# A change to a kernel

A Trainium2 kernel in raw Bass. Each change is traced through the code before it is run; then its result is given, and at the end why.

## The inputs

From the reference program:

~~~python
D_MODEL = 1024
BATCH = 1
SEQ = 256
DEPTH = 2
N_A_LAYERS = DEPTH // 2
N_B_LAYERS = DEPTH - N_A_LAYERS
D_FF = 2816
RWKV_HEAD = 64
RWKV_HEADS = D_MODEL // RWKV_HEAD
LORA_DECAY = 64
LORA_AAA = 64
LORA_GATE = 160
RWKV_LN_EPS = 64e-5
N_SHIFT_MIX = 6
DIFF_HEAD = 64
DIFF_HEADS = D_MODEL // (2 * DIFF_HEAD)
DIFF_V_HEAD = 2 * DIFF_HEAD
Q_BLOCK = 128
NORM_EPS = 1e-6
SUBLN_EPS = 1e-5
DEPTH_2 = 1
CHUNK = 64
HEAD_DIM = 64
RMS_EPS = 1e-6
NEG_INF = -1e30
SWA_Q_HEADS = 8
SWA_KV_HEADS = 2
SWA_GROUP = SWA_Q_HEADS // SWA_KV_HEADS
SWA_WINDOW = 128
SWA_WINDOW_CHUNKS = SWA_WINDOW // CHUNK
SWA_KEYS = (SWA_WINDOW_CHUNKS + 1) * CHUNK
SWA_WIDTH = SWA_Q_HEADS * HEAD_DIM
SWA_KV_WIDTH = SWA_KV_HEADS * HEAD_DIM
SB_HEADS = 8
SB_WIDTH = SB_HEADS * HEAD_DIM
SB_BLOCK = 128
N_BRANCHES = 2
IN_WIDTH = SWA_WIDTH + 2 * SWA_KV_WIDTH + 3 * SB_WIDTH + N_BRANCHES * D_MODEL
PEER_HEADS = 8
PEER_N_KEYS = 128
PEER_N_EXPERTS = PEER_N_KEYS * PEER_N_KEYS
PEER_QUERY_DIM = 256
def setup_inputs(seed=0):
    out = dict(first_inputs(seed))
    for name, value in second_inputs(seed + 1).items():
        if name != "x":
            out[name + "_2"] = value
    return out
def setup_inputs(seed=0):
    import zlib
    import numpy as np
    out = dict(_drawn_inputs(seed))
    spreads = {}
    factors = {'mix_norm': 2.719,
     'rwkv_w1': 4.083,
     'rwkv_w2': 4.118,
     'rwkv_a0': 2.799,
     'rwkv_k_k': 5.094,
     'rwkv_k_a': 4.238,
     'rwkv_ln_g': 4.64,
     'rwkv_ln_b': 3.757,
     'kv_norm': 3.61,
     'k_norm': 4.727,
     'diff_q_norm': 4.956,
     'diff_subln': 5.141,
     'mix_norm_gain_2': 3.862,
     'gate_bias_2': 2.985,
     'swa_q_gain_2': 8.0,
     'swa_k_gain_2': 8.0,
     'swa_sinks_2': 6.143,
     'ffn_norm_gain_2': 15.98}
    for name, (base, spread) in spreads.items():
        noise = np.random.default_rng([zlib.crc32(name.encode()), seed]).standard_normal(out[name].shape)
        drawn = base * np.exp(spread * noise) if base else spread * noise
        out[name] = jnp.asarray(drawn.astype(out[name].dtype))
    for name, factor in factors.items():
        out[name] = (out[name] * factor).astype(out[name].dtype)
    return out
~~~

## The kernel

This version passes the check below. Parts that the changes do not touch are left out, as marked.

~~~python
import math
from contextlib import ExitStack
import numpy as np
import concourse.bass as bass
import concourse.mybir as mybir
from concourse.alu_op_type import AluOpType as ALU
F32 = mybir.dt.float32
F32R = mybir.dt.float32r
U32 = mybir.dt.uint32
BF16 = mybir.dt.bfloat16
ACT = mybir.ActivationFunctionType
AX = mybir.AxisListType
P = 128
T = 256
TB = T // P
D = 1024
KC = D // P
FF = 2816
FC = FF // P
UNIT = 2048
TILE = 1024
RAW_SLOTS = 4
SLOTS = 3
BANK = 512
HEADS = 16
HD = 64
DH = 8
KEYS = 128
# ... lines 29 to 39 left out
FFN_TILES = 3 * FC
# ... lines 41 to 45 left out
    out, at = {}, 0
# ... lines 47 to 50 left out
FIRST, N_TILES = offsets(STAGES)
# ... lines 52 to 67 left out
    def mark(self, *keys, by=1):
        self.count += by
        for key in keys:
            self.values[key] = self.count
        return self.semaphore, by
    def at(self, key):
        return self.semaphore, self.values[key] if key in self.values else self.first_time()
# ... lines 75 to 87 left out
def across(ap, n):
    return ap.unsqueeze(1).to_broadcast([P, n, ap.shape[1]])
def by_head(ap, width=HD):
    return ap.rearrange("p (h i) -> p h i", i=width)
def col(k, name, n=0, size=KC):
    a = COL_AT[name][0] + n * size
    return k.cols[:, a:a + size]
# ... lines 95 to 108 left out
def load_tile(k, n):
    sync, slot = k.sync, n % RAW_SLOTS
    if n >= RAW_SLOTS:
        last = n - RAW_SLOTS
        sync.wait_ge(*(k.tile_used.at(last) if unsplit(last) else low_made(k, last)))
# ... lines 114 to 116 left out
def split_high(k, upto):
    scalar = k.scalar
    while k.high_at < min(upto, N_TILES):
        n = k.high_at
        if unsplit(n):
            k.high_at += 1
            continue
        scalar.wait_ge(*k.landed[n % RAW_SLOTS].at(n))
        if n >= SLOTS:
            scalar.wait_ge(*k.tile_used.at(n - SLOTS))
        scalar.activation(k.high[:, n % SLOTS, :], k.raw[:, n % RAW_SLOTS, :], ACT.Copy).then_inc(
            *k.tile_high_made.mark(n))
        k.high_at += 1
def split_low(k, upto):
    vector = k.vector
    while k.low_at < min(upto, N_TILES):
        n = k.low_at
        if not on_pool(n) and not unsplit(n):
            vector.wait_ge(*k.tile_high_made.at(n))
            vector.tensor_tensor(k.low[:, n % SLOTS, :], k.raw[:, n % RAW_SLOTS, :],
                                 k.high[:, n % SLOTS, :].bitcast(F32), ALU.subtract).then_inc(*k.tile_low_made.mark(n))
        k.low_at += 1
# ... lines 139 to 147 left out
def take(k):
    n = k.taken
    k.taken += 1
    k.tensor.wait_ge(*low_made(k, n))
    return n, (k.high[:, n % SLOTS, :], k.low[:, n % SLOTS, :])
# ... lines 153 to 157 left out
def bank(k, name, emptied, key):
    b = k.bank_order[k.bank_turn % len(k.bank_order)]
    k.bank_turn += 1
    if k.bank_emptied[b]:
        before, at = k.bank_emptied[b]
        k.tensor.wait_ge(*before.at(at))
# ... lines 164 to 169 stand in the diff
    return k.psum[:, k.bank_of.get(name, 0), :]
def products(k, out, still, moving, first, last):
    k.tensor.matmul(out, still[0], moving[0], start=first, stop=False)
    k.tensor.matmul(out, still[0], moving[1], start=False, stop=False)
    return k.tensor.matmul(out, still[1], moving[0], start=False, stop=last)
def part(pair, *index):
    return (pair[0][index], pair[1][index])
EVERY = slice(None)
def block(tb):
    return slice(tb * P, (tb + 1) * P)
def half_of(n):
    return slice(n * BANK, (n + 1) * BANK)
def feature_major(k, ps, src, ready=None, passed=None):
    n, pair = take(k)
    pair = tuple(t.rearrange("p (k n) -> p k n", k=KC) for t in pair)
# ... lines 185 to 187 left out
        ins = products(k, ps, part(pair, EVERY, c, EVERY), part(src, EVERY, c, EVERY), c == 0, c == KC - 1)
        if passed:
            passed(c, ins)
    ins.then_inc(*k.tile_used.mark(n))
    return n
def feature_major_side_by_side(k, ps, both, ready=None):
# ... lines 194 to 200 left out
        ins = k.tensor.matmul(ps, high[:, c, :], both[:, c, :, :], start=(c == 0), stop=(c == KC - 1),
                              skip_group_check=True)
        if c == 0:
            k.tensor.matmul(ps[:, 0:T], low[:, c, :], both[:, c, 0, :], start=False, stop=False, skip_group_check=True)
    ins.then_inc(*k.tile_used.mark(n))
def tensor_features(k, stage, src, ready=None):
    first, end = FIRST[stage]
    for g in range((end - first) // 2):
        ps = bank(k, (stage, g), k.features_out, (stage, g))
# ... lines 210 to 212 left out
def tensor_tokens(k, stage, src, out, ready=None, chunks=KC, first=0, width=BANK, after={}):
    at, end = FIRST[stage]
    rows = TILE // width
    for g in range((end - at) * rows // chunks):
        ps = [bank(k, (stage, tb, g), out, (stage, tb, g)) for tb in range(TB)]
        for c0 in range(0, chunks, rows):
            n, pair = take(k)
            pair = tuple(t.rearrange("p (k n) -> p k n", k=rows) for t in pair)
            for tb in range(TB):
                for c in range(rows):
                    if ready:
                        ready(tb, first + c0 + c)
                    ins = products(k, ps[tb][:, 0:width], part(src, EVERY, first + c0 + c, block(tb)),
                                   part(pair, EVERY, c, EVERY), c0 + c == 0, c0 + c == chunks - 1)
                if tb == 0 and c0 + rows == chunks:
                    ins.then_inc(*k.bank_summed.mark((stage, tb, g)))
            ins.then_inc(*k.tile_used.mark(n))
        ready = None
        if g in after:
            after[g]()
def turn(k, ps, src, n=4):
    for c in range(n):
        ins = k.tensor.transpose(ps[:, c * P:(c + 1) * P], src[:, c * P:(c + 1) * P], k.ident)
# ... lines 236 to 239 left out
    after = NORMS[s]
    return k.x_loaded[tb].at("x") if after is None else k.x_updated.at((after, tb, half))
def scalar_norm(k, s, xn, whole, ahead, parts=True):
    scalar = k.scalar
    for tb in range(TB):
# ... lines 245 to 252 left out
    scalar.activation(xn[:, 1, :], k.x[:, 1, :], ACT.Copy, scale=k.small[:, 1:2]).then_inc(
        *k.scaled_by_scalar.mark((s, 1)))
    for tb in range(TB if parts else 0):
# ... lines 256 to 259 left out
def vector_norm(k, s, xn, whole, gain, ahead, parts=True):
    vector = k.vector
    for tb in range(TB):
# ... lines 263 to 271 left out
    def low(tb, half):
        chunks = slice(4 * half, 4 * half + 4)
        vector.wait_ge(*k.h_high_made.at((s, tb, half)))
        vector.tensor_tensor(k.hT[1][:, chunks, block(tb)], whole[:, chunks, block(tb)],
                             k.hT[0][:, chunks, block(tb)].bitcast(F32), ALU.subtract).then_inc(
                                 *k.h_low_made.mark((s, tb, half)))
    for i, (tb, half) in enumerate(pieces):
# ... lines 279 to 289 left out
    for tb in range(TB):
# ... lines 291 to 295 left out
    for tb in range(TB):
# ... lines 297 to 314 left out
def tensor_x(k, s):
    waits = [bool(e) and e[0] is k.x_updated and e[1][2] == 1 for e in k.bank_emptied]
    use_banks(k, sorted((4, 5, 6, 7, 0, 1, 2, 3), key=lambda b: waits[b]))
    for c in range(KC):
        ps = bank(k, ("x", s, c), k.h_low_made, (s, c))
        for tb in range(TB):
# ... lines 321 to 324 left out
def scalar_x(k, s, ahead, to=None):
    scalar, to = k.scalar, to or k.hT
    def squares(half):
        for tb in range(TB if s != "ffn10" else 0):
# ... lines 329 to 334 left out
    for c in range(KC):
        scalar.wait_ge(*k.x_turned.at((s, c)))
        scalar.activation(to[0][:, c, :], result(k, ("x", s, c))[:, 0:T], ACT.Copy, scale=gain_of(k, s, c)).then_inc(
# ... lines 338 to 347 left out
    for tb in range(TB if s != "ffn10" else 0):
# ... lines 349 to 356 left out
    for tb in range(TB):
        k.pool.wait_ge(*k.mean_made.at((s, tb)))
        k.pool.tensor_tensor(root(k, tb), root(k, tb), k.minus_half[:, 0:1], ALU.pow).then_inc(*k.root_made.mark((s, tb)))
def vector_diagonal(k, s, diagonal):
    for tb in range(TB):
        k.vector.wait_ge(*root_known(k, s, tb))
        k.vector.tensor_scalar(half_root(k, tb), root(k, tb), 0.5, None, ALU.mult)
        k.vector.tensor_scalar(diagonal[:, block(tb)], k.ident, root(k, tb), None, ALU.mult).then_inc(
            *k.root_spread.mark((s, "diagonal")))
def tensor_spread_root(k, s, ones, diagonal):
    ps = bank(k, (s, "root"), k.low_sum_out, (s, "root"))
# ... lines 368 to 372 left out
def x_by_feature(k, s):
    return lambda c: k.tensor.wait_ge(*k.h_low_made.at((s, c)))
def x_by_token(k, s):
    return lambda tb, c: tb or k.tensor.wait_ge(*k.h_low_made.at((s, c)))
def h_by_token(k, s):
    def ready(tb, c):
        if c % 4 == 0:
            k.tensor.wait_ge(*k.h_low_made.at((s, tb, c // 4)))
    return ready
def vector_add(k, stage, tile):
    vector = k.vector
    for g in range(2):
        split_low(k, tile(g) + SLOTS)
        for tb in range(TB):
            vector.wait_ge(*(k.tile_used.at(tile(g)) if tb else k.bank_summed.at((stage, tb, g))))
            xs = k.x[:, tb, half_of(g)]
            vector.tensor_tensor(xs, result(k, (stage, tb, g)), xs, ALU.add).then_inc(
                *k.x_updated.mark((stage, tb, g), (NAMED_AFTER[stage], tb, g)))
# ... lines 391 to 397 left out
        n, pair = take(k)
# ... lines 399 to 403 left out
        for tb, half in ((0, 0), (1, 0), (0, 1), (1, 1)):
# ... lines 405 to 418 left out
    for tb in range(TB):
# ... lines 420 to 449 left out
def vector_ffn(k, s):
# ... lines 451 to 477 left out
    last = base + FFN_TILES - 1
    split_low(k, last + SLOTS - 1)
    for tb, half in ((0, 0), (1, 0), (0, 1), (1, 1)):
# ... lines 481 to 484 left out
def rwkv_rooms(k):
# ... lines 486 to 489 left out
    r.update(
# ... lines 491 to 496 left out
        sums=late[:, 0, :], centred=late[:, 1, :], p_in=u(0), p_inv=u(14),
# ... lines 498 to 524 left out
def four(g, tb=0):
# ... lines 526 to 549 left out
def tensor_rwkv(k):
# ... lines 551 to 558 left out
        ps = bank(k, name, k.lora_hidden, name)
# ... lines 560 to 565 left out
    pair = (("lora_w", 3, slice(0, 64)), ("lora_a", 4, slice(64, P)))
    ps = [bank(k, name, k.lora_hidden, name) for name, _, _ in pair]
# ... lines 568 to 570 left out
        for i, (name, n, rows) in enumerate(pair):
# ... lines 572 to 578 left out
        ps = [bank(k, (name, c), k.lora_out, (name, c)) for name, _, _ in pair]
# ... lines 580 to 584 left out
    ps = bank(k, "norms", k.key_norm, "largest")
# ... lines 586 to 588 left out
        ins = tensor.matmul(ps[0:HEADS, 0:T], r["sel"][:, c, :], r["square"][:, c * T:(c + 1) * T], start=(c == 0),
                            stop=(c == KC - 1))
# ... lines 591 to 596 left out
    for tb in range(TB):
# ... lines 598 to 605 left out
        ps = bank(k, ("spread", c), k.key_normed, c)
# ... lines 607 to 611 left out
        ps = bank(k, ("w_r", g), k.scaled, ("r", g))
# ... lines 613 to 621 left out
    for g in range(2):
        if g:
            tensor_bonus(k)
        ps = [bank(k, ("w_v", tb, g), k.v_out, ("w_v", tb, g)) for tb in range(TB)]
        for c0 in range(0, KC, 2):
# ... lines 627 to 630 left out
            for tb in range(TB):
                for c in range(2):
                    still, last = values[:, c0 + c, block(tb)], c0 + c == KC - 1
# ... lines 634 to 644 left out
    ps = bank(k, "bonus", k.scaled, "bonus")
    tensor.wait_ge(*k.rk_made.at("rk"))
    tensor.wait_ge(*k.key_norm.at("bonus_sel"))
    for tb in range(TB):
# ... lines 649 to 655 left out
        for i, c0 in enumerate((0, 4)):
# ... lines 657 to 660 left out
def tensor_w_o(k):
    tensor, first = k.tensor, FIRST["w_o"][0]
# ... lines 663 to 670 left out
    for g in range(2):
        ps = [bank(k, ("w_o", tb, g), k.x_updated, ("w_o", tb, g)) for tb in range(TB)]
        for c0 in range(0, KC, 2):
            if (g, c0) not in early:
                n, pair = take(k)
                early[g, c0] = n, tuple(t.rearrange("p (k n) -> p k n", k=2) for t in pair)
                last = pass_tile(ps[0], early[g, c0][1], 0, c0)
# ... lines 678 to 690 left out
    ps = bank(k, ("turned y", tb, half), k.y_low_made, (tb, half))
# ... lines 692 to 696 left out
        ps = [bank(k, (kind, tb, 2 * gg + h), taken_out, (kind, tb, 2 * gg + h)) for h in range(2)]
# ... lines 698 to 709 left out
    for tb in range(TB):
        ps = [bank(k, ("X5", tb, beta), out[tb], ("X5", tb, beta)) for beta in range(2)]
# ... lines 712 to 719 left out
    for tb in range(TB):
        ps = [bank(k, ("TIT5", tb, beta), out[tb], ("TIT5", tb, beta)) for beta in range(2)]
# ... lines 722 to 742 left out
        ps = bank(k, ("X6", 0, half), out[0], ("X6", 0, half))
# ... lines 744 to 749 left out
        ps = bank(k, ("X6", 1, half), out[1], ("X6", 1, half)), bank(k, ("TIT6", 0, half), out[0], ("TIT6", 0, half))
# ... lines 751 to 758 left out
        ps = bank(k, ("TIT6", 1, half), out[1], ("TIT6", 1, half))
# ... lines 760 to 797 left out
    def add(ps, half, term, first=False, last=False):
# ... lines 799 to 808 left out
        ps = per_head("w", tb, half)
# ... lines 810 to 822 left out
        ps = per_head("y", tb, half)
# ... lines 824 to 833 left out
        ps = bank(k, "state", k.state_made, "S0")
# ... lines 835 to 900 left out
    more = [None, (3, 0), (3, 1), (4, 0), (4, 1), (5, 0), (5, 1), None]
# ... lines 902 to 919 left out
        ins = vector.tensor_tensor_scan(r["sums"][:, cols], r["keep"], r["sig"][:, cols], 0.0, ALU.mult, ALU.add)
    ins.then_inc(*k.decays.mark("sums"))
    vector.wait_ge(*k.decays.at("sums"))
    vector.tensor_copy(mid, blk(r["sums"])[:, :, P // 2 - 1])
    vector.tensor_copy(end, blk(r["sums"])[:, :, P - 1]).then_inc(*k.decays.mark("ends"))
# ... lines 925 to 951 left out
    vector.scalar_tensor_tensor(out=a_s[:, :, 0], in0=a_s[:, :, 0], scalar=-1.0, in1=r["first"], op0=ALU.mult, op1=ALU.mult)
# ... lines 953 to 957 left out
        cols, ps = half_of(g), result(k, ("w_r", g))
# ... lines 959 to 989 left out
        step = r["scratch"][:, 0:below * so_far].rearrange("p (i c) -> p i c", c=so_far)
# ... lines 991 to 1029 left out
    S0, ps = r["S0"], result(k, "state")
# ... lines 1031 to 1129 left out
def scalar_rwkv(k):
# ... lines 1131 to 1142 left out
    def evac_k(g):
        split_high(k, first_k + 2 * g + 1 + SLOTS)
        scalar.wait_ge(*k.tile_used.at(first_k + 2 * g + 1))
        ps = result(k, ("w_k", g))
        scalar.activation(r["kT"][:, 2 * g:2 * g + 2, :], ps.rearrange("p (c t) -> p c t", t=T), ACT.Copy)
        for i in range(2):
            c = 2 * g + i
            ins = scalar.activation(r["kk"][:, c, :], ps[:, i * T:(i + 1) * T], ACT.Identity,
                                    scale=col(k, "k_k")[:, c:c + 1])
# ... lines 1152 to 1181 left out
    for c in range(KC):
        ins = scalar.activation(r["rate"][:, c * T:(c + 1) * T], r["aT"][:, c, :], ACT.Identity,
                                scale=col(k, "k_a")[:, c:c + 1], bias=r["one_less_k_a"][:, c:c + 1])
# ... lines 1185 to 1189 left out
    for tb in range(TB):
# ... lines 1191 to 1197 left out
    scalar.activation(r["carry_scale"], r["carry_scale"], ACT.Exp, scale=-DECAY).then_inc(*k.decayed.mark("carry"))
    split_high(k, first_r + 4 + SLOTS)
    scalar.wait_ge(*k.scaled.at("k'"))
    for tb in range(TB):
# ... lines 1202 to 1206 left out
    for quarter in range(QUARTERS):
        if quarter == 2:
            split_high(k, first_r + 5 + SLOTS)
        rows = rows_of(quarter)
        ins = scalar.activation(r["diagonal"][rows, :, :], r["MT"][rows, :, rows], ACT.Copy)
    ins.then_inc(*k.mt_made.mark("diagonal"))
    for g in range(2):
        scalar.wait_ge(*k.tile_used.at(first_v + 4 * g + 3))
        for tb in range(TB):
            scalar.activation(r["v_tok"][:, tb, half_of(g)], result(k, ("w_v", tb, g)), ACT.Copy).then_inc(
                *k.v_out.mark(("w_v", tb, g)))
        if g == 0:
            scalar.wait_ge(*k.small_turned.at("TI"))
            for quarter in range(2):
                rows = rows_of(quarter)
# ... lines 1222 to 1277 left out
def pool_rwkv(k):
# ... lines 1279 to 1281 left out
    pool.wait_ge(*k.decays.at("sums"))
# ... lines 1283 to 1294 left out
    for quarter in (2, 3, 0, 1):
        rows = rows_of(quarter)
        pool.tensor_copy(r["TIT"][rows, :, rows], r["turned"][rows, :, :].rearrange("p i q -> p q i")).then_inc(
            *k.small_copied.mark("TIT"))
        pool.wait_ge(*k.small_copied.now())
    for tb in range(TB):
        pool_factors(k, tb)
    for tb in range(TB):
# ... lines 1303 to 1337 left out
def kv_rooms(k):
    r = k.room["kv"]
    scratch, shared = r["scratch"], r["shared"]
    r.update(whole=fm(scratch[:, 0, :]), xn=tm(scratch[:, 1, :]), k_tok=tm(scratch[:, 2, :]), square=scratch[:, 0, 0:BANK],
             kT=fm(shared[:, 0, :]), v_tok=tm(shared[:, 1, :]))
# ... lines 1343 to 1345 left out
def tensor_kv(k):
    r = k.room["kv"]
    tensor_x(k, "kv")
    def turn_keys(g):
        for tb in range(TB):
            ps = bank(k, ("keys", tb, g), k.keys_made, (tb, g))
            k.tensor.wait_ge(*k.keys_normed.at((tb, g)))
            turn(k, ps, r["piece"](tb, g)).then_inc(*k.keys_turned.mark((tb, g)))
    tensor_tokens(k, "w_kv", k.hT, k.kv_out, x_by_token(k, "kv"), after={2: lambda: turn_keys(0), 3: lambda: turn_keys(1)})
def scalar_kv(k):
    scalar, r, first = k.scalar, k.room["kv"], FIRST["w_kv"][0]
    scalar_x(k, "kv", first + SLOTS)
    for g in range(4):
        last = first + 4 * g + 3
        split_high(k, last + SLOTS)
        scalar.wait_ge(*k.tile_used.at(last))
        for tb in range(TB):
            dst = (r["k_tok"] if g < 2 else r["v_tok"])[:, tb, half_of(g % 2)]
            scalar.wait_ge(*root_known(k, "kv", tb))
            scalar.activation(dst, result(k, ("w_kv", tb, g)), ACT.Copy, scale=root(k, tb)).then_inc(
                *k.kv_out.mark(("w_kv", tb, g)))
def vector_kv(k):
    vector, r, first = k.vector, k.room["kv"], FIRST["w_kv"][0]
    vector_x(k, "kv", first + SLOTS)
    def sums(g):
        for tb in range(TB):
            vector.wait_ge(*k.kv_out.at(("w_kv", tb, g)))
            vector_square_sum(k, r["piece"](tb, g), 8, 1e-6, r["square"], r["ss"](tb, g), k.keys_summed, (tb, g))
    def scale(g):
        for tb in range(TB):
            vector_scale_heads(k, r["piece"](tb, g), r["ss"](tb, g), k.keys_root, (tb, g), k.keys_normed)
    def take_out(g):
        for tb in range(TB):
            vector.wait_ge(*k.keys_turned.at((tb, g)))
            vector.tensor_scalar(r["kT"][:, 4 * g:4 * g + 4, block(tb)],
                                 result(k, ("keys", tb, g)).rearrange("p (c t) -> p c t", t=P), col(k, "k_norm", 0, 1), 1.0,
                                 ALU.mult, ALU.mult).then_inc(*k.keys_made.mark((tb, g)))
    vector.wait_ge(*k.h_low_made.now())
# ... lines 1384 to 1393 left out
    split_low(k, first + 15 + SLOTS - 1)
# ... lines 1395 to 1399 left out
        for tb in range(TB):
            pool_root(k, r["ss"](tb, g), 8, k.keys_summed, (tb, g), k.keys_root)
def diff_rooms(k):
    r = k.room["diff"]
    u = lambda i: r["arena"][:, i, :]
    r.update(whole=fm(u(0)), xn=tm(u(1)), q_tok=tm(u(1)), o_tok=tm(u(1)), square=u(2)[:, 0:BANK], qT=fm(u(4)),
             turned=lambda n: u(9)[:, (n % 4) * BANK:(n % 4) * BANK + BANK], work=lambda n: u(5 + n % 4), lam=u(3)[:, 0:4 * HD],
             pairs=u(3)[:, BANK:BANK + 2 * HD], sums=k.small[:, 16:18], neg_lam=k.small[:, 18:19],
             subln=k.small[:, 19:20], stat=lambda n: k.small[:, 128 + 8 * (n % 4):136 + 8 * (n % 4)])
    r["piece"] = lambda tb, g: r["q_tok"][:, tb, half_of(g)]
    r["ss"] = lambda tb, g: k.small[:, 64 + 16 * tb + 8 * g:72 + 16 * tb + 8 * g]
    r["out_square"] = lambda tb: u(2)[:, half_of(tb)]
# ... lines 1412 to 1417 stand in the diff
def sync_diff(k):
    sync, r, A = k.sync, k.room["diff"], k.A
    sync.wait_ge(*k.tile_used.at(FIRST["ffn10"][1] - 1))
    a = CONST_AT["causal_dist"][0]
    sync.dma_start(r["dist"][:, :], A["consts"][:, a:a + 3 * P]).then_inc(*k.loaded["dist"].mark("dist", by=16))
    lam = A["lam"]
    sync.dma_start(r["lam"], bass.AP(lam.tensor, lam.offset, [[0, P], [1, lam.shape[1]]])).then_inc(
        *k.loaded["lam"].mark("lam", by=16))
def tensor_diff(k):
# ... lines 1427 to 1448 stand in the diff
        weights = r["work"](n)[:, 2 * T:2 * T + (qb + 1) * P]
        ps = bank(k, ("turned", n), k.turned_out, n)
        tensor.wait_ge(*k.weights_made.at(n))
        turn(k, ps, weights, qb + 1).then_inc(*k.weights_turned.mark(n))
    def values(n):
        h, qb = DIFF_UNITS[n]
        ps = bank(k, ("values", n), k.attended, n)
        tensor.wait_ge(*k.turned_out.at(n))
        for c in range(qb + 1):
            ins = tensor.matmul(ps[:, 0:P], r["turned"](n)[:, c * P:(c + 1) * P], shared["v_tok"][:, c, h * P:(h + 1) * P],
                                start=(c == 0), stop=(c == qb))
        ins.then_inc(*k.values_done.mark(n))
    def turn_out(half):
        for tb in range(TB):
# ... lines 1463 to 1497 stand in the diff
        for m in range(2):
            ins = scalar.activation(s[:, m, :], s[:, m, :], ACT.Exp, bias=st[:, m:m + 1], accum_out=st[:, 2 + m:3 + m])
        ins.then_inc(*k.softened.mark(n))
    def turned(n):
        h, qb = DIFF_UNITS[n]
        scalar.wait_ge(*k.weights_turned.at(n))
        scalar.activation(r["turned"](n)[:, 0:(qb + 1) * P], result(k, ("turned", n))[:, 0:(qb + 1) * P], ACT.Copy).then_inc(
            *k.turned_out.mark(n))
    def take_out(n):
        h, qb = DIFF_UNITS[n]
        scalar.wait_ge(*k.values_done.at(n))
        scalar.activation(r["o_tok"][:, qb, h * P:(h + 1) * P], result(k, ("values", n))[:, 0:P], ACT.Copy).then_inc(
            *k.attended.mark(n))
    def out_high(half):
        for tb in range(TB):
# ... lines 1513 to 1519 stand in the diff
        if 0 <= step - 4 < units:
# ... lines 1521 to 1531 stand in the diff
    lam, done = r["lam"].rearrange("p (a b i) -> p a b i", a=2, b=2), k.lam_steps
    pairs = r["pairs"].rearrange("p (a i) -> p a i", a=2)
    vector.wait_ge(*k.loaded["lam"].at("lam"))
    vector.tensor_tensor(pairs, lam[:, :, 0, :], lam[:, :, 1, :], ALU.mult).then_inc(*done.mark())
    vector.wait_ge(*done.now())
    vector.tensor_reduce(r["sums"], pairs, AX.X, ALU.add).then_inc(*done.mark("sums"))
    vector.tensor_scalar(r["subln"], col(k, "subln", 0, 1), 1.0 - LAM_INIT, None, ALU.mult).then_inc(*done.mark("subln"))
    def sums(g):
        for tb in range(TB):
            vector.wait_ge(*k.q_out.at(("diff_w_q", tb, g)))
            vector_square_sum(k, r["piece"](tb, g), 8, 1e-6, r["square"], r["ss"](tb, g), k.keys_summed, ("q", tb, g))
# ... lines 1543 to 1567 stand in the diff
        keys, slope = (qb + 1) * P, 2.0 ** (-8.0 * (h + 1) / DH)
        s, st = diff_scores(k, n), r["stat"](n)
# ... lines 1570 to 1579 stand in the diff
        h, qb = DIFF_UNITS[n]
        s, st, made = diff_scores(k, n), r["stat"](n), k.weights_made
        vector.wait_ge(*k.softened.at(n))
        vector.reciprocal(st[:, 4:6], st[:, 2:4]).then_inc(*made.mark())
# ... lines 1584 to 1586 left out
        vector.scalar_tensor_tensor(out=r["work"](n)[:, 2 * T:2 * T + (qb + 1) * P], in0=s[:, 0, :], scalar=st[:, 4:5],
                                    in1=s[:, 1, :], op0=ALU.mult, op1=ALU.add).then_inc(*made.mark(n))
    def out_norm(half):
        for tb in range(TB):
            vector.wait_ge(*k.attended.at(8 * half + 7))
            vector_square_sum(k, r["o_tok"][:, tb, half_of(half)], 4, 1e-5, r["out_square"](tb), r["out_ss"](tb, half),
                              k.out_summed, (tb, half), width=P)
    def out_scale(half):
        for tb in range(TB):
            vector_scale_heads(k, r["o_tok"][:, tb, half_of(half)], r["out_ss"](tb, half), k.out_root, (tb, half),
                               k.out_normed, width=P)
    def out_low(half):
        chunks = slice(4 * half, 4 * half + 4)
        for tb in range(TB):
            vector.wait_ge(*k.out_high_made.at((tb, half)))
            vector.scalar_tensor_tensor(out=k.hT[1][:, chunks, block(tb)],
# ... lines 1603 to 1624 stand in the diff
    for g in range(2):
        for tb in range(TB):
            pool_root(k, r["ss"](tb, g), 8, k.keys_summed, ("q", tb, g), k.keys_root)
    for half in range(2):
        for tb in range(TB):
# ... lines 1630 to 1634 left out
    r.update(window=m[:, 0:3 * P], before=m[:, 3 * P:6 * P], before_neg=m[:, 6 * P:9 * P], bias=u(0), sinks=k.small[:, 16:24],
             ones=u(9)[:, 0:P], diagonal=u(9)[:, P:P + T], root=u(9)[:, P + T:P + 2 * T], q_a=tm(u(1))[:, :, 0:BANK],
             kv_a=u(2)[:, 0:2 * T].rearrange("p (b c) -> p b c", b=TB),
             k_dup=u(2)[:, 2 * T:4 * T].rearrange("p (b g d i) -> p b g d i", b=TB, g=2, d=2),
             qbT=fm(u(3))[:, 0:4, :], kbT=fm(u(3))[:, 4:8, :], v_b=u(4)[:, 0:D].rearrange("p (b c) -> p b c", b=TB),
             gates=[u(5), u(6)], qaT=fm(u(7))[:, 0:4, :], kaT=fm(u(7))[:, 4:6, :], square=u(8)[:, 0:BANK],
# ... lines 1641 to 1647 left out
STICKS_AHEAD = 3
def mix2_units():
    sticks = [(c, qb, True) for c in range(4) for qb in range(TB)]
    windows = [(c, qb, False) for c in range(4) for qb in range(TB)]
    units = sticks[:STICKS_AHEAD]
# ... lines 1653 to 1659 left out
def mix2_area(k, n, area=0):
    keys = (MIX2_UNITS[n][1] + 1) * P
    return k.room["mix2"]["work"](n)[:, area * 2 * T:area * 2 * T + 2 * keys].rearrange("p (h k) -> p h k", h=2)
def sync_mix2(k):
    sync, r, A = k.sync, k.room["mix2"], k.A
    sync.wait_ge(*k.tile_used.at(FIRST["ffn11"][1] - 1))
# ... lines 1666 to 1671 left out
def tensor_mix2(k):
# ... lines 1673 to 1677 left out
    first = FIRST["in_qk_b"][0]
    for g in range(4):
        ps = bank(k, ("in_qk_b", g), k.features_out if g < 2 else k.ka_made, ("in_qk_b", g))
# ... lines 1681 to 1693 left out
        before, key = k.bank_emptied[b]
# ... lines 1695 to 1701 left out
    def scores(n):
        c, qb, stick = MIX2_UNITS[n]
        keys = (qb + 1) * P
        qT, kT, chunk = (r["qbT"], r["kbT"], c) if stick else (r["qaT"], r["kaT"], c // 2)
        ps = [bank(k, ("scores2", n, h), k.scores_out, (2, n, h)) for h in range(2)]
        for h in range(2):
            rows = slice(h * HD, (h + 1) * HD)
            ins = tensor.matmul(ps[h][:, 0:keys], qT[rows, c, block(qb)], kT[rows, chunk, 0:keys], start=True, stop=True)
        ins.then_inc(*k.scores_done.mark((2, n)))
    def turn_weights(n):
        c, qb, stick = MIX2_UNITS[n]
        area = r["work"](n)[:, 4 * T:6 * T] if stick else r["work"](n)[:, 0:2 * T]
        tensor.wait_ge(*(k.stick_made.at(n) if stick else k.softened.at((2, n))))
        ps = bank(k, ("turned2", n), k.turned_out if stick else k.window_turned_out, (2, n))
        turn(k, ps, area, 2 * (qb + 1)).then_inc(*k.weights_turned.mark((2, n)))
    def values(n):
        c, qb, stick = MIX2_UNITS[n]
        blocks = qb + 1
        v = r["v_b"] if stick else r["kv_a"]
        ps = bank(k, ("values2", n), k.attended, (2, n))
# ... lines 1722 to 1730 left out
    def gate(i):
        g, c0 = i // 4, 2 * (i % 4)
# ... lines 1733 to 1740 left out
        ins.then_inc(*k.tile_used.mark(n))
    units = len(MIX2_UNITS)
    last_stick, last_window = (max(n for n in range(units) if MIX2_UNITS[n][2] == stick) for stick in (True, False))
    def turn_y(name, last):
        for tb in range(TB):
            ps = bank(k, (name, tb), k.y2_low_made, (name, tb))
            tensor.wait_ge(*k.attended.at((2, last)))
# ... lines 1748 to 1782 left out
def scalar_mix2(k):
# ... lines 1784 to 1786 left out
    def copied(stage, dst, width=BANK):
        last = FIRST[stage][1] - 1
        split_high(k, last + SLOTS)
        scalar.wait_ge(*k.tile_used.at(last))
        for tb in range(TB):
            scalar.wait_ge(*root_known(k, "mix2", tb))
            scalar.activation(dst[:, tb, :], result(k, (stage, tb, 0))[:, 0:width], ACT.Copy, scale=root(k, tb)).then_inc(
# ... lines 1794 to 1798 left out
    for g in range(2):
        split_high(k, first + 2 * g + 1 + SLOTS)
        scalar.wait_ge(*k.tile_used.at(first + 2 * g + 1))
        src = result(k, ("in_qk_b", g)).rearrange("p (c t) -> p c t", t=T)
        scalar.activation(r["qbT"][:, 2 * g:2 * g + 2, :], src, ACT.Copy, scale=HD ** -0.5).then_inc(
            *k.features_out.mark(("in_qk_b", g)))
    copied("in_v_b", r["v_b"])
    def soften_window(n):
        s, st = mix2_area(k, n), r["stat"](n)
        scalar.wait_ge(*k.scores_out.at((2, n, "top")))
# ... lines 1809 to 1812 left out
    def soften_stick(n):
        z, e, done = mix2_area(k, n, 0), mix2_area(k, n, 1), k.stick_logs
        scalar.wait_ge(*k.scores_out.at((2, n, 1)))
        scalar.activation(e, z, ACT.Abs).then_inc(*done.mark())
        scalar.wait_ge(*done.now())
        scalar.activation(e, e, ACT.Exp, scale=-1.0).then_inc(*done.mark())
        scalar.wait_ge(*done.now())
        scalar.activation(e, e, ACT.Ln, bias=1.0).then_inc(*done.mark(n))
    def weigh_stick(n):
        pre, lb = mix2_area(k, n, 1), mix2_area(k, n, 2)
        keys = (MIX2_UNITS[n][1] + 1) * P
# ... lines 1824 to 1827 left out
    def turned(n):
        keys = 2 * (MIX2_UNITS[n][1] + 1) * P
        scalar.wait_ge(*k.weights_turned.at((2, n)))
        scalar.activation(r["turned"](n)[:, 0:keys], result(k, ("turned2", n))[:, 0:keys], ACT.Copy).then_inc(
            *k.turned_out.mark((2, n)))
    def take_out(n):
        c, qb, stick = MIX2_UNITS[n]
# ... lines 1835 to 1840 left out
        for h in range(2):
            ins = scalar.activation(to[:, h * HD:(h + 1) * HD], ps[:, h * HD:(h + 1) * HD], ACT.Copy,
                                    scale=r["stat"](n)[:, 4 + h:5 + h])
# ... lines 1844 to 1855 left out
    units = len(MIX2_UNITS)
# ... lines 1857 to 1892 left out
def vector_mix2(k):
# ... lines 1894 to 1936 left out
    def scored_window(n):
        c, qb, stick = MIX2_UNITS[n]
        keys = (qb + 1) * P
# ... lines 1940 to 1944 left out
        for h in range(2):
            slope = 2.0 ** (-8.0 * (2 * c + h + 1) / 8)
# ... lines 1947 to 1962 left out
    def copy_stick(n):
# ... lines 1964 to 1967 left out
        qb = MIX2_UNITS[n][1]
# ... lines 1969 to 1972 left out
    def weigh_stick(n):
        c, qb, stick = MIX2_UNITS[n]
# ... lines 1975 to 1986 left out
    def turned(n):
        keys = 2 * (MIX2_UNITS[n][1] + 1) * P
# ... lines 1989 to 2005 left out
    units = len(MIX2_UNITS)
# ... lines 2007 to 2029 left out
    for name, i in (("up_sb", 0), ("up_swa", 1)):
        for g in range(2):
            last = FIRST[name][0] + 2 * g + 1
# ... lines 2033 to 2066 left out
def peer_rooms(k):
# ... lines 2068 to 2070 left out
    r.update(unit=unit, whole=fm(unit(2)), ones=unit(3)[:, 0:P], diagonal=unit(3)[:, P:P + T], root=unit(3)[:, P + T:P + 2 * T],
             keys=unit(7).rearrange("p (s k) -> p s k", k=KEYS),
             qT=active[:, 8 * 8:8 * 10, :], score=[unit(12 + tb).rearrange("p (s k) -> p s k", k=KEYS) for tb in range(TB)],
# ... lines 2074 to 2118 left out
def tensor_peer(k):
# ... lines 2120 to 2126 left out
    def scores(h):
# ... lines 2128 to 2537 left out
def rooms(k, nc):
# ... lines 2539 to 2553 left out
    shared = room("kv", shared=([P, 2, UNIT], F32))
# ... lines 2555 to 2741 left out
def token_tiles(w, width=BANK):
    k, n = w.shape
    rows = TILE // width
    return w.reshape(k // (rows * P), rows, P, n // width, width).transpose(3, 0, 2, 1, 4).reshape(-1, P, TILE)
# ... lines 2746 to 2769 left out
def kernel(**inputs):
# ... lines 2771 to 2773 left out
    arrays = {"x": a["x"].reshape(TB, P, D)}
    cat = lambda *v: np.concatenate(v, axis=1)
    arrays["cols"] = cat(
# ... lines 2777 to 2780 left out
    arrays["consts"] = constants()
    arrays["ffn_in"] = a["ffn_w_in"].reshape(2, 2, KC, P, 2, FC, P).transpose(0, 1, 5, 4, 3, 2, 6).reshape(
        2, 2, FC, 2, P, TILE)
    arrays["ffn_out"] = a["ffn_w_out"].reshape(2, 2, FC, P, D)
    rows = lambda w: w.reshape(KC, P, -1).transpose(1, 0, 2)
    arrays["lora_in"] = np.concatenate([rows(a["rwkv_w1"][0]), rows(a["rwkv_a1"][0])], axis=2).reshape(P, KC * P)
    arrays["g1"] = rows(a["rwkv_g1"][0]).reshape(P, KC * 160)
    arrays["lora_out"] = cat(a["rwkv_w2"][0], a["rwkv_a2"][0])
    arrays["g2"] = a["rwkv_g2"][0]
    w_rkv = a["rwkv_w_rkv"][0]
    arrays["w_r"], arrays["w_k"], arrays["w_v"] = feature_tiles(w_rkv[0]), feature_tiles(w_rkv[1]), token_tiles(w_rkv[2])
    arrays["w_o"] = token_tiles(a["rwkv_w_o"][0])
# ... lines 2793 to 2799 stand in the diff
    arrays["in_kv_a"] = token_tiles(w[:, 512:768], 256)
    arrays["in_qk_b"] = feature_tiles(w[:, 768:1792])
    arrays["in_v_b"] = token_tiles(w[:, 1792:2304])
    arrays["in_gates"] = token_tiles(w[:, 2304:])
    arrays["gate_bias"] = a["gate_bias_2"]
    arrays["sinks"] = a["swa_sinks_2"]
    arrays["up_swa"], arrays["up_sb"] = token_tiles(a["w_up_swa_2"][0]), token_tiles(a["w_up_sb_2"][0])
    arrays["w_out"] = token_tiles(a["w_out_2"][0])
    arrays["peer_q"] = feature_tiles(a["peer_w_q_2"][0])
    arrays["sub_keys"] = a["peer_sub_keys_2"][0].reshape(16, P, P).transpose(2, 0, 1).reshape(P, 16 * P)
    u = a["peer_u_2"][0].reshape(KEYS, KEYS, KC, P)
    arrays["peer_u"] = u.transpose(1, 3, 2, 0).reshape(KEYS, P, TILE)
    arrays["peer_v"] = a["peer_v_2"][0].reshape(KEYS, KEYS, D).transpose(1, 0, 2)
    launch = {f"{name}_dram": np.ascontiguousarray(value) for name, value in arrays.items()}
# ... lines 2814 to 2825 left out
~~~

## The check

Each version is built for the chip and then run in the instruction-level simulator with its race detector on. The run must end, and the outputs must be finite and agree with the reference within bounds. A version can fail by a data race, a semaphore race, a deadlock, NaN or inf, wrong values, a read of memory that it has not written, or a refusal by the build. The simulator fills memory that was never written with NaN and refuses most reads of bytes that still belong to an earlier tile.

## Change 1, to the kernel above

~~~diff
--- before.py
+++ after.py
@@ -164,6 +164,9 @@
     k.bank_emptied[b] = (emptied, key)
     k.bank_of[name] = b
     return k.psum[:, b, :]
+def banks_in_turn(k):
+    at = k.bank_turn % len(k.bank_order)
+    return k.bank_order[at:] + k.bank_order[:at]
 def use_banks(k, banks):
     k.bank_order, k.bank_turn = list(banks), 0
 def result(k, name):
@@ -1412,6 +1415,7 @@
     r["out_ss"] = lambda tb, half: k.small[:, 32 + 8 * tb + 4 * half:36 + 8 * tb + 4 * half]
     return r
 DIFF_UNITS = [(h, qb) for h in range(DH) for qb in range(TB)]
+OUT_STEPS = (16, 17)
 def diff_scores(k, n):
     h, qb = DIFF_UNITS[n]
     return k.room["diff"]["work"](n)[:, 0:2 * T].rearrange("p (m k) -> p m k", m=2)[:, :, 0:(qb + 1) * P]
@@ -1427,22 +1431,39 @@
     tensor, r = k.tensor, k.room["diff"]
     shared = k.room["kv"]
     tensor_x(k, "diff")
-    tensor_tokens(k, "diff_w_q", k.hT, k.q_out, x_by_token(k, "diff"))
-    for g in range(2):
+    first_q = FIRST["diff_w_q"][0]
+    def query_tile(i, ps):
+        g, c0 = i // 4, 2 * (i % 4)
+        n, pair = take(k)
+        pair = tuple(t.rearrange("p (k n) -> p k n", k=2) for t in pair)
+        for tb in range(TB):
+            for c in range(c0, c0 + 2):
+                if tb == 0 and g == 0:
+                    tensor.wait_ge(*k.h_low_made.at(("diff", c)))
+                ins = products(k, ps[tb], part(k.hT, EVERY, c, block(tb)), part(pair, EVERY, c - c0, EVERY), c == 0,
+                               c == KC - 1)
+            if tb == 0 and c0 + 2 == KC:
+                ins.then_inc(*k.bank_summed.mark(("diff_w_q", tb, g)))
+        ins.then_inc(*k.tile_used.mark(n))
+    def query_banks(g):
+        return [bank(k, ("diff_w_q", tb, g), k.q_out, ("diff_w_q", tb, g)) for tb in range(TB)]
+    def turn_queries(g):
         for tb in range(TB):
             ps = bank(k, ("queries", tb, g), k.keys_made, ("q", tb, g))
             tensor.wait_ge(*k.keys_normed.at(("q", tb, g)))
             turn(k, ps, r["piece"](tb, g)).then_inc(*k.keys_turned.mark(("q", tb, g)))
-    tensor.wait_ge(*k.keys_made.at(("q", 1, 1)))
-    tensor.wait_ge(*k.keys_made.at((1, 1)))
     def scores(n):
         h, qb = DIFF_UNITS[n]
         keys = (qb + 1) * P
-        ps = [bank(k, ("scores", n, m), k.scores_out, (n, m)) for m in range(2)]
+        ps = bank(k, ("scores", n), k.scores_out, n)
+        if n == 0:
+            tensor.wait_ge(*k.keys_made.at((1, 1)))
+        if h % 4 == 0 and qb == 0:
+            tensor.wait_ge(*k.keys_made.at(("q", 1, h // 4)))
         for m in range(2):
             rows = slice(m * HD, (m + 1) * HD)
-            ins = tensor.matmul(ps[m][:, 0:keys], r["qT"][rows, h, block(qb)], shared["kT"][rows, h, 0:keys], start=True,
-                                stop=True)
+            ins = tensor.matmul(ps[:, m * T:m * T + keys], r["qT"][rows, h, block(qb)], shared["kT"][rows, h, 0:keys],
+                                start=True, stop=True)
         ins.then_inc(*k.scores_done.mark(n))
     def turn_weights(n):
         h, qb = DIFF_UNITS[n]
@@ -1463,35 +1484,72 @@
             ps = bank(k, ("out", tb, half), k.out_low_made, (tb, half))
             tensor.wait_ge(*k.out_normed.at((tb, half)))
             turn(k, ps, r["o_tok"][:, tb, half_of(half)]).then_inc(*k.out_turned.mark((tb, half)))
+    def out_tile(i, ps):
+        g, c0 = i // 2 % 2, 4 * (i // 4) + 2 * (i % 2)
+        n, pair = take(k)
+        pair = tuple(t.rearrange("p (k n) -> p k n", k=2) for t in pair)
+        for tb in range(TB):
+            if c0 % 4 == 0:
+                tensor.wait_ge(*k.out_low_made.at((tb, c0 // 4)))
+            for c in range(2):
+                ins = products(k, ps[g][tb], part(k.hT, EVERY, c0 + c, block(tb)), part(pair, EVERY, c, EVERY), c0 + c == 0,
+                               c0 + c == KC - 1)
+            if tb == 0 and c0 + 2 == KC:
+                ins.then_inc(*k.bank_summed.mark(("diff_w_o", tb, g)))
+        ins.then_inc(*k.tile_used.mark(n))
+    ps = query_banks(0)
+    for i in range(4):
+        query_tile(i, ps)
+    ps = query_banks(1)
+    use_banks(k, banks_in_turn(k)[:-2])
+    query_tile(4, ps)
+    query_tile(5, ps)
+    turn_queries(0)
+    query_tile(6, ps)
     units = len(DIFF_UNITS)
-    for step in range(units + 5):
+    for step in range(units + 4):
         if 0 <= step - 4 < units:
             values(step - 4)
         if 0 <= step - 3 < units:
             turn_weights(step - 3)
         if step < units:
             scores(step)
+        if step == 1:
+            query_tile(7, ps)
+        if step == 5:
+            turn_queries(1)
         if step == units - 1:
             turn_out(0)
+            free = banks_in_turn(k)
+            held = [b for b in range(8) if b not in free] + free[0:2]
+            use_banks(k, held)
+            sums = [[bank(k, ("diff_w_o", tb, g), k.x_updated, ("diff_w_o", tb, g)) for tb in range(TB)] for g in range(2)]
+            use_banks(k, free[2:])
+        if step in OUT_STEPS:
+            out_tile(OUT_STEPS.index(step), sums)
+    for i in range(len(OUT_STEPS), 4):
+        out_tile(i, sums)
     turn_out(1)
-    def out_ready(tb, c):
-        if c % 4 == 0:
-            tensor.wait_ge(*k.out_low_made.at((tb, c // 4)))
-    tensor_tokens(k, "diff_w_o", k.hT, k.x_updated, out_ready)
+    for i in range(4, 8):
+        out_tile(i, sums)
+    use_banks(k, range(8))
 def scalar_diff(k):
     scalar, r, first = k.scalar, k.room["diff"], FIRST["diff_w_q"][0]
     scalar_x(k, "diff", first + SLOTS)
-    for g in range(2):
-        last = first + 4 * g + 3
-        split_high(k, last + SLOTS)
-        scalar.wait_ge(*k.tile_used.at(last))
-        for tb in range(TB):
+    def copy_queries(g):
+        for tb in range(TB):
+            if tb == 0:
+                scalar.wait_ge(*k.bank_summed.at(("diff_w_q", tb, g)))
+            else:
+                scalar.wait_ge(*k.tile_used.at(first + 4 * g + 3))
             scalar.wait_ge(*root_known(k, "diff", tb))
             scalar.activation(r["piece"](tb, g), result(k, ("diff_w_q", tb, g)), ACT.Copy, scale=root(k, tb)).then_inc(
                 *k.q_out.mark(("diff_w_q", tb, g)))
+    split_high(k, first + 3 + SLOTS)
+    copy_queries(0)
+    split_high(k, first + 5 + SLOTS)
     scalar.wait_ge(*k.lam_steps.at("sums"))
     scalar.activation(r["sums"], r["sums"], ACT.Exp).then_inc(*k.lam_exp.mark("exp"))
-    split_high(k, FIRST["diff_w_o"][0] + SLOTS)
     def soften(n):
         s, st = diff_scores(k, n), r["stat"](n)
         scalar.wait_ge(*k.scores_out.at((n, "top")))
@@ -1513,7 +1571,7 @@
             scalar.wait_ge(*k.out_turned.at((tb, half)))
             scalar.activation(k.hT[0][:, 4 * half:4 * half + 4, block(tb)], result(k, ("out", tb, half)).rearrange(
                 "p (c t) -> p c t", t=P), ACT.Copy, scale=r["subln"]).then_inc(*k.out_high_made.mark((tb, half)))
-    units = len(DIFF_UNITS)
+    units, out = len(DIFF_UNITS), FIRST["diff_w_o"][0]
     for step in range(units + 5):
         if 0 <= step - 5 < units:
             take_out(step - 5)
@@ -1521,11 +1579,20 @@
             turned(step - 4)
         if 0 <= step - 2 < units:
             soften(step - 2)
-        if step == units:
+        if step == 1:
+            split_high(k, out)
+            split_high(k, out + 2)
+        if step == 2:
+            copy_queries(1)
+            split_high(k, out + 3)
+        if step == units - 1:
             out_high(0)
+        if step in OUT_STEPS:
+            split_high(k, out + SLOTS + 1 + OUT_STEPS.index(step))
+    split_high(k, out + 4 + SLOTS)
     out_high(1)
-    for g in range(2):
-        split_high(k, FIRST["diff_w_o"][0] + 4 * g + 3 + SLOTS)
+    for last in (5, 7):
+        split_high(k, out + last + SLOTS)
 def vector_diff(k):
     vector, r, first = k.vector, k.room["diff"], FIRST["diff_w_q"][0]
     vector_x(k, "diff", first + SLOTS)
@@ -1543,25 +1610,23 @@
     def scale(g):
         for tb in range(TB):
             vector_scale_heads(k, r["piece"](tb, g), r["ss"](tb, g), k.keys_root, ("q", tb, g), k.keys_normed)
+    def take_queries(g):
+        for tb in range(TB):
+            vector.wait_ge(*k.keys_turned.at(("q", tb, g)))
+            vector.tensor_scalar(r["qT"][:, 4 * g:4 * g + 4, block(tb)],
+                                 result(k, ("queries", tb, g)).rearrange("p (c t) -> p c t", t=P), col(k, "q_norm", 0, 1),
+                                 HD ** -0.5, ALU.mult, ALU.mult).then_inc(*k.keys_made.mark(("q", tb, g)))
     split_low(k, first + 3 + SLOTS)
     sums(0)
     split_low(k, first + 4 + SLOTS)
     scale(0)
-    split_low(k, first + 7 + SLOTS)
-    sums(1)
-    scale(1)
-    for g in range(2):
-        for tb in range(TB):
-            vector.wait_ge(*k.keys_turned.at(("q", tb, g)))
-            vector.tensor_scalar(r["qT"][:, 4 * g:4 * g + 4, block(tb)],
-                                 result(k, ("queries", tb, g)).rearrange("p (c t) -> p c t", t=P), col(k, "q_norm", 0, 1),
-                                 HD ** -0.5, ALU.mult, ALU.mult).then_inc(*k.keys_made.mark(("q", tb, g)))
+    split_low(k, first + 5 + SLOTS)
     vector.wait_ge(*k.lam_exp.at("exp"))
     vector.tensor_tensor(r["neg_lam"], r["sums"][:, 1:2], r["sums"][:, 0:1], ALU.subtract).then_inc(*done.mark())
     vector.wait_ge(*done.now())
     vector.tensor_scalar(r["neg_lam"], r["neg_lam"], LAM_INIT, None, ALU.subtract).then_inc(*done.mark("lam"))
     vector.wait_ge(*done.now())
-    split_low(k, FIRST["diff_w_o"][0] + SLOTS)
+    take_queries(0)
     vector.wait_ge(*k.loaded["dist"].at("dist"))
     def scored(n):
         h, qb = DIFF_UNITS[n]
@@ -1570,10 +1635,9 @@
         vector.wait_ge(*k.scores_done.at(n))
         if n >= 4:
             vector.wait_ge(*k.weights_turned.at(n - 4))
-        for m in range(2):
-            vector.scalar_tensor_tensor(out=s[:, m, :], in0=r["dist"][:, qb * P:qb * P + keys], scalar=slope,
-                                        in1=result(k, ("scores", n, m))[:, 0:keys], op0=ALU.mult, op1=ALU.add).then_inc(
-                                            *k.scores_out.mark((n, m)))
+        vector.scalar_tensor_tensor(out=s, in0=across(r["dist"][:, qb * P:qb * P + keys], 2), scalar=slope,
+                                    in1=result(k, ("scores", n)).rearrange("p (m t) -> p m t", m=2)[:, :, 0:keys],
+                                    op0=ALU.mult, op1=ALU.add).then_inc(*k.scores_out.mark(n))
         vector.wait_ge(*k.scores_out.now())
         vector.tensor_reduce(st[:, 0:2], s, AX.X, ALU.max, negate=True).then_inc(*k.scores_out.mark((n, "top")))
     def weigh(n):
@@ -1603,22 +1667,35 @@
                                         in0=result(k, ("out", tb, half)).rearrange("p (c t) -> p c t", t=P),
                                         scalar=r["subln"], in1=k.hT[0][:, chunks, block(tb)].bitcast(F32), op0=ALU.mult,
                                         op1=ALU.subtract).then_inc(*k.out_low_made.mark((tb, half)))
-    units = len(DIFF_UNITS)
+    units, out = len(DIFF_UNITS), FIRST["diff_w_o"][0]
     for step in range(units + 5):
         if 0 <= step - 3 < units:
             weigh(step - 3)
         if 0 <= step - 1 < units:
             scored(step - 1)
+        if step in (1, 2):
+            split_low(k, out + step)
+        if step == 3:
+            sums(1)
+        if step == 4:
+            scale(1)
+        if step == 5:
+            split_low(k, out + 3)
+        if step == 6:
+            take_queries(1)
+        if step == units - 3:
+            out_norm(0)
         if step == units - 2:
-            out_norm(0)
-        if step == units - 1:
             out_scale(0)
-        if step == units + 2:
+        if step == units:
             out_low(0)
+        if step - 1 in OUT_STEPS:
+            split_low(k, out + SLOTS + 1 + OUT_STEPS.index(step - 1))
     out_norm(1)
     out_scale(1)
+    split_low(k, out + 4 + SLOTS - 1)
     out_low(1)
-    vector_add(k, "diff_w_o", lambda g: FIRST["diff_w_o"][0] + 4 * g + 3)
+    vector_add(k, "diff_w_o", lambda g: out + (5, 7)[g])
 def pool_diff(k):
     r = k.room["diff"]
     pool_x(k, "diff")
@@ -2793,7 +2870,7 @@
     arrays["ln"] = cat(a["rwkv_ln_g"], a["rwkv_ln_b"])
     arrays["w_kv"] = token_tiles(a["w_kv"])
     arrays["diff_w_q"] = token_tiles(a["diff_w_q"][0])
-    arrays["diff_w_o"] = token_tiles(a["diff_w_o"][0])
+    arrays["diff_w_o"] = token_tiles(a["diff_w_o"][0])[[0, 1, 4, 5, 2, 3, 6, 7]]
     arrays["lam"] = a["diff_lambda"].reshape(1, 4 * HD)
     w = a["w_in_2"][0]
     arrays["in_q_a"] = token_tiles(w[:, 0:512])
~~~

### Trace

1. Hunks in order.
- `banks_in_turn`: reads the bank rotation.
- `OUT_STEPS = (16, 17)`: steps that carry output tiles.
- `tensor_diff`: per-tile `query_tile`, a rotation without two held banks, one bank for both score maps, `out_tile`, held `sums` banks.
- `scalar_diff`: `copy_queries` split, `split_high` limits moved.
- `vector_diff`: `take_queries` split, one 3-D `scalar_tensor_tensor`, moved `split_low`, `sums`, `scale`, `out_*`.
- `kernel`: `diff_w_o` tiles permuted by `[0, 1, 4, 5, 2, 3, 6, 7]`.

2. Does the permutation match `out_tile`? With `g, c0 = i // 2 % 2, 4 * (i // 4) + 2 * (i % 2)`, i=0..7 gives (0,0),(0,2),(1,0),(1,2),(0,4),(0,6),(1,4),(1,6). `token_tiles` puts the column group outermost, so the originals are 0,1,4,5,2,3,6,7. They agree. `bank_summed` falls on i=5 and i=7, matching `out + (5, 7)[g]`.

3. Banks, naming the rotation after `tensor_x` b0..b7. Its eight banks bring the turn back to 0, as far as the printed lines show. Queries g=0 take b0,b1 and g=1 take b2,b3. `banks_in_turn(k)[:-2]` is then b4,b5,b6,b7,b0,b1, so the open g=1 sums are protected. `turn_queries(0)` takes b4,b5; scores 0, 1 and 2 take b6, b7, b0. At step 3 the turned weights take b1 and scores 3 takes b4. Bank b0 waits on `q_out` of g=0, which the scalar engine marks before its loop. `turn_queries(1)` at step 5 takes b5 (after attended 0) and b6 (after turned_out 1), both marked in scalar step 5.

4. At step 15 the number of turns is 2+3+2+3+5+30+2 = 47, and 47 mod 6 = 5. So `free` is b1,b4,b5,b6,b7,b0, and `held` is the two query banks plus b1,b4. Bank b1 waits for scores_out 14 (vector step 15); b4 waits for attended 11 (scalar step 16). Can scalar reach step 16? Its step 15 ends with `out_high(0)`, which needs `turn_out(0)`, already issued on the tensor queue before the held banks are claimed. The remaining rotation b5,b6,b7,b0 carries values 12, turn 13, values 13, turn 14, values 14, turn 15, values 15. Their waits are turned_out 12, scores_out 15, the two out_low marks of half 0, attended 12, turned_out 13, attended 13. Each comes from an earlier or equal step, so no cycle forms.

5. Weight tiles. `query_tile(7)` needs low of first+7. `split_high(k, first + 5 + SLOTS)` reaches it and waits for tile first+4, used before the loop; vector `split_low(k, first + 5 + SLOTS)` follows. Tile out+2 waits for first+7, issued at tensor step 1. Tile out+3 is split at scalar step 16 after `out_tile(0)`, which needs `out_low(0)` at vector step 16 and `out_high(0)` at scalar step 15. Tile out+4 waits for out+1 at step 17. Tiles out+5 and out+6 wait for out+2 and out+3, which precede `turn_out(1)`. Tile out+7 waits for out+4, after `out_low(1)`; vector asks for it only in `vector_add`. The slot order holds. This assumes the two stages adjoin; the stage list is left out.

6. Second query half. `copy_queries(1)` at scalar step 2 waits on `bank_summed` and tile first+7. Vector `sums(1)` at step 3 waits on `q_out`, `scale(1)` comes at step 4, tensor turns at step 5, `take_queries(1)` at step 6. First use is scores 8, where `if h % 4 == 0 and qb == 0` waits for `("q", 1, 1)`; scores 0 waits for `("q", 1, 0)` and `(1, 1)`. The removed waits are replaced.

7. `q_tok` and `o_tok` are both `tm(u(1))`. Does `take_out` overwrite live queries? Units 0..7 write columns 0..511, whose transposes precede values 0 on the tensor queue, and the Trainium skill's TensorE page says matmuls complete in program order. Columns 512 onward are written from unit 8, long after `turn_queries(1)`. `out_high(0)` overwrites `hT` at scalar step 15, after scalar itself waited for tile first+7. No overlap.

8. The vector instruction: out [128,2,keys] in SBUF, in0 a broadcast SBUF view, in1 a PSUM view with step 256. There is only one PSUM tensor input, and 2*256 fp32 fill exactly one bank. Legal. `scores_out.mark(n)` serves the new bank key, and `now()` covers the reduce.

9. Now the score matmuls: `rows = slice(m * HD, (m + 1) * HD)` with `ps[:, m * T:m * T + keys]`. For m=0 the operands stand on partitions 0..63, for m=1 on 64..127. Old code gave each m its own bank; new code uses one bank. Do the two start flags hurt? The second clears written-bits over the bank, but neither product accumulates further, so the values stand.

10. Are the two writes kept apart in time? The operands' start partitions choose the row tile, so m=0 and m=1 run on row tiles 0 and 64. They are issued back to back with no wait; only the second carries `then_inc`. The Trainium skill's PSUM page says different row tiles cannot access one PSUM bank at the same time, that software must synchronise them, and that such a pair into one bank and quadrant raises a collision; disjoint columns of one bank give no protection. Its TensorE page says matmuls on different row groups run concurrently, starting about 4 ns apart. Output partitions are 0..127 in both cases, so all four quadrants are shared. In-order completion does not separate the streams.

11. Does any printed line close it? None lies between the two matmuls. For unit 0 both write 128 columns, for unit 1 both write 256, and the same holds through unit 15. Retained `tensor_mix2` scores use `for h in range(2)]` banks for the same two row halves, and the lora pair takes a bank per name. The suspicion stands as an unordered pair of accesses to one bank.

12. Weighing: tiles, banks, slots, waits and shapes close with no cycle. The single fault found is the two row tiles writing one score bank, first met at `scores(0)`. Whether the check's detector covers two writes of the same engine is uncertain, which leaves a real chance of a pass. The forecast is a PSUM bank conflict.

Verdict before the run: it fails with a data race (chance of passing: 43 in 100).

### Result

The version failed with a data race.

~~~text
PsumBankConflict: PSUM bank conflict (core 0): PE WRITE(psum) and the earlier PE WRITE(psum) both use PSUM bank 1, partitions 0-31, and nothing orders them: the earlier instruction is PE instruction #4508 and engine PE is only synchronized with PE instructions through #4495. PSUM collision: two Tensor Engine matmuls from different row tiles (stationary operands at SBUF partitions 0 and 64, tiling mode 64x128) write the same PSUM bank quadrant (partitions 0-127 and 0-127) without ordering. The PE array runs different row tiles of one tiling mode concurrently; on trn2 this is NRT error 1004 (PSUM_COLLISION) at 4 or more fp32 columns per matmul and silently wrong sums at 1-2 columns.
Prior Instruction I-6673 :  PE Matmult wait:S[keys_made]>=6 out=[dt.float32@psum_set+512:[[4096, 128], [1, 128]]] in=[dt.float32@kv_shared_set:[[4096, 64], [1, 128]], dt.float32@diff_arena_set+8192:[[20480, 64], [1, 128]]] start_tensor_calc=True stop_tensor_calc=True tile_size=(64, 128) tile_position=(0, 0) 
Current Instruction I-6674 :  PE Matmult out=[dt.float32@psum_set+768:[[4096, 128], [1, 128]]] in=[dt.float32@kv_shared_set+262144:[[4096, 64], [1, 128]], dt.float32@diff_arena_set+1318912:[[20480, 64], [1, 128]]] start_tensor_calc=True stop_tensor_calc=True tile_size=(64, 128) tile_position=(64, 0)  update:S[scores_done]++1
~~~

## Trying a fix

Step 10 found this fault: I-6673 and I-6674 are the m=0 and m=1 matmuls of `scores(0)`, row tiles 0 and 64, both in bank 1. A repair must order the second after the first's completion; a semaphore wait does so and keeps the shared bank.

~~~diff
--- before.py
+++ after.py
@@ -1465,4 +1465,7 @@
             ins = tensor.matmul(ps[:, m * T:m * T + keys], r["qT"][rows, h, block(qb)], shared["kT"][rows, h, 0:keys],
                                 start=True, stop=True)
+            if m == 0:
+                ins.then_inc(*k.scores_done.mark(("first", n)))
+                tensor.wait_ge(*k.scores_done.at(("first", n)))
         ins.then_inc(*k.scores_done.mark(n))
     def turn_weights(n):
~~~

The m=1 matmul now starts only after the m=0 matmul has completed, in every unit. The extra increment moves the recorded counts, and the vector waits read those through `at(n)`. The wait depends only on an earlier instruction of the same queue, so it adds no cycle. The key `("first", n)` avoids the `(2, n)` keys of `tensor_mix2`. The remaining risk is a later fault in slots or banks that the early stop hid. Chance of passing: 86 in 100.

The patched version passed the check.

The pass confirms that waiting on `("first", n)` cures the fault in the simulator; the patched version was not run on a chip. It also lets the moved tiles, held banks and later waits through the check, though no run tested those hunks alone. The patch keeps the shared bank and the single vector instruction, and gives up the overlap of the two row tiles within a unit. Ordering the two matmuls is not the only repair, though the try says that a repair must do so: one bank per map, as before the change, would also keep the two writes apart.

## Why change 1 failed

The deciding rule stands on the Trainium skill's PSUM page: different row tiles may not write one bank quadrant at the same time, disjoint columns included, and software must order them. Before the change, `for m in range(2)]` took one bank per map, so the two matmuls could overlap without meeting. By that page a chip would report the collision too, with error 1004 at four or more columns per matmul (not run).

The trace in hindsight. The forecast was right, and by the real cause: steps 9 to 11 decided it.

The first run settles the doubt in step 12: the detector does cover two writes of the same engine. It stopped at unit 0, too early to test the later waits.

Steps 3 and 5 rested on left-out lines, for the bank order and the adjoining stages. The patched version ran through those parts and passed, which fits the trace naming no second fault.

To carry over. When a change merges the outputs of matmuls of one tiling mode whose operands start at different partitions (here 0 and 64) into one quadrant of a PSUM bank, check for a wait or an explicit drain between them; disjoint columns and in-order completion do not protect the bank.
